# A change to a kernel

A Trainium2 kernel in Tile. Each change is traced through the code before it is run; then its result is given, and at the end why.

## The inputs

From the reference program:

~~~python
D_MODEL = 1024
BATCH = 1
SEQ = 2048
DEPTH = 2
HEAD_DIM = 64
N_HEADS = D_MODEL // HEAD_DIM
MEM_LEN = 256
MEM_HEADS = 4
SB_HEADS = (N_HEADS - MEM_HEADS) // 2
DIFF_HEADS = (N_HEADS - MEM_HEADS) // 2
DIFF_QK_DIM = HEAD_DIM // 2
DIFF_V_DIM = 2 * DIFF_QK_DIM
SWA_Q_HEADS = N_HEADS - MEM_HEADS
SWA_KV_HEADS = SWA_Q_HEADS // 4
SWA_GROUP = SWA_Q_HEADS // SWA_KV_HEADS
WINDOW = 128
BLOCK = 128
ROPE_THETA = 500000.0
ROPE_FRACTION = 4
MIX_WIDTH = N_HEADS * HEAD_DIM
DEEPNORM_ALPHA = (2 * DEPTH) ** 0.25
DEEPNORM_BETA = (8 * DEPTH) ** -0.25
LN_EPS = 1e-5
NEG_BIG = -1e30
N_EVEN = (DEPTH + 1) // 2
N_ODD = DEPTH // 2
EVEN_WIDTHS = (SB_HEADS * HEAD_DIM, SB_HEADS * HEAD_DIM, SB_HEADS * HEAD_DIM,
               DIFF_HEADS * 2 * DIFF_QK_DIM, DIFF_HEADS * 2 * DIFF_QK_DIM, DIFF_HEADS * DIFF_V_DIM,
               MEM_HEADS * HEAD_DIM, MIX_WIDTH)
EVEN_VALUE_SLOTS = (2, 5)
ODD_VALUE_SLOTS = (2,)
EVEN_IN = sum(EVEN_WIDTHS)
ODD_IN = sum(ODD_WIDTHS)
def setup_inputs(seed: int = 0) -> dict:
    key = jax.random.key(seed)
    ks = jax.random.split(key, 16)
    def nrm(k, shape, std):
        return std * jax.random.normal(k, shape, jnp.float32)
    fan = D_MODEL ** -0.5
    x = nrm(ks[0], (BATCH, SEQ, D_MODEL), 1.0)
    mem = nrm(ks[1], (BATCH, MEM_LEN, D_MODEL), 1.0)
    offsets = jax.random.randint(ks[2], (BATCH, 1), 0, 4096, dtype=jnp.int32)
    positions = offsets + jnp.arange(SEQ, dtype=jnp.int32)[None, :]
    memkv_scale = jnp.concatenate([jnp.ones((MEM_HEADS * HEAD_DIM,), jnp.float32),
                                   jnp.full((MEM_HEADS * HEAD_DIM,), DEEPNORM_BETA, jnp.float32)])
    out_std = MIX_WIDTH ** -0.5 * DEEPNORM_BETA
    return {
        'x': x,
        'mem': mem,
        'positions': positions,
        'w_in_even': nrm(ks[3], (N_EVEN, D_MODEL, EVEN_IN), fan) * _col_scale(EVEN_WIDTHS, EVEN_VALUE_SLOTS),
        'w_memkv_even': nrm(ks[4], (N_EVEN, D_MODEL, 2 * MEM_HEADS * HEAD_DIM), fan) * memkv_scale,
        'diff_lambda_even': nrm(ks[5], (N_EVEN, 4, DIFF_QK_DIM), 0.1),
        'diff_subln_even': 1.0 + nrm(ks[6], (N_EVEN, DIFF_V_DIM), 0.02),
        'w_out_even': nrm(ks[7], (N_EVEN, MIX_WIDTH, D_MODEL), out_std),
        'ln_g_even': 1.0 + nrm(ks[8], (N_EVEN, D_MODEL), 0.02),
        'ln_b_even': nrm(ks[9], (N_EVEN, D_MODEL), 0.02),
        'w_in_odd': nrm(ks[10], (N_ODD, D_MODEL, ODD_IN), fan) * _col_scale(ODD_WIDTHS, ODD_VALUE_SLOTS),
        'w_memkv_odd': nrm(ks[11], (N_ODD, D_MODEL, 2 * MEM_HEADS * HEAD_DIM), fan) * memkv_scale,
        'sinks_odd': nrm(ks[12], (N_ODD, SWA_Q_HEADS), 0.5),
        'w_out_odd': nrm(ks[13], (N_ODD, MIX_WIDTH, D_MODEL), out_std),
        'ln_g_odd': 1.0 + nrm(ks[14], (N_ODD, D_MODEL), 0.02),
        'ln_b_odd': nrm(ks[15], (N_ODD, D_MODEL), 0.02),
    }
def setup_inputs(seed=0):
    import zlib
    import numpy as np
    out = dict(_drawn_inputs(seed))
    spreads = {}
    factors = {'mem': 7.758,
     'w_memkv_even': 8.0,
     'diff_lambda_even': 8.0,
     'diff_subln_even': 8.0,
     'ln_g_even': 3.0,
     'ln_b_even': 2.848,
     'w_memkv_odd': 8.0,
     'sinks_odd': 64.0,
     'w_out_odd': 3.693,
     'ln_g_odd': 8.247,
     'ln_b_odd': 8.228}
    for name, (base, spread) in spreads.items():
        noise = np.random.default_rng([zlib.crc32(name.encode()), seed]).standard_normal(out[name].shape)
        drawn = base * np.exp(spread * noise) if base else spread * noise
        out[name] = jnp.asarray(drawn.astype(out[name].dtype))
    for name, factor in factors.items():
        out[name] = (out[name] * factor).astype(out[name].dtype)
    return out
~~~

## The kernel

This version passes the check below. Parts that the changes do not touch are left out, as marked.

~~~python
import math
from contextlib import ExitStack, contextmanager
import concourse.bass as bass
import concourse.tile as tile
from concourse import mybir
F32 = mybir.dt.float32
F32R = mybir.dt.float32r
BF16 = mybir.dt.bfloat16
I32 = mybir.dt.int32
AF = mybir.ActivationFunctionType
ALU = mybir.AluOpType
AX = mybir.AxisListType
S = 2048
D = 1024
P = 128
NB = S // P
TC = 512
NT = S // TC
NEG = -1e30
ALPHA = 4.0 ** 0.25
# ... lines 21 to 42 left out
class PinnedCore:
    def __init__(self, nc, tc, engines=("tensor", "vector", "scalar", "gpsimd")):
        for e in ("sync", "tensor", "vector", "scalar", "gpsimd"):
            setattr(self, e, Pinned(getattr(nc, e), tc) if e in engines else getattr(nc, e))
class Net:
    def __init__(self, ctx, tc, ins, out):
# ... lines 49 to 52 left out
        self.sb = ctx.enter_context(tc.tile_pool(name="sb", bufs=1))
        self.dr = ctx.enter_context(tc.tile_pool(name="dr", bufs=1, space=bass.MemoryType.DRAM))
        self.n = 0
        self.turns = {}
    def nm(self, base):
        self.n += 1
        return f"{base}_{self.n}"
    @contextmanager
    def phase(self, bufs, banks):
        old = getattr(self, "state", None)
        with ExitStack() as ctx:
# ... lines 64 to 71 stand in the diff
        width = {"big": 2048, "wo": 1024, "row": 2176, "ks": 2048, "ex": 2048,  "w": 1024, "rx": 1024, "gb": 1024, "kv": 2048, "cs": 1024, "vg": 1024}.get(tag, 512)
        n, pool = self.state[0][tag]
        return pool.tile([P, width] if shape is None else shape, dt, tag=tag, bufs=n, name=self.nm(tag))
    def psum(self, tag, shape=None):
        n, pool = self.state[1][tag]
        return pool.tile([P, 512] if shape is None else shape, F32, tag=tag, bufs=n, name=self.nm("ps" + tag))
    def tiny(self, w=8, dt=F32, tag="tiny", bufs=12):
        return self.sb.tile([P, w], dt, tag=tag, bufs=bufs, name=self.nm(tag))
    def dma(self, out, in_):
        out, in_ = (x.bitcast(F32) if x.dtype == F32R else x for x in (out, in_))
        self.nc.sync.dma_start(out, in_)
    def turn(self, key, pattern):
        k = self.turns.get(key, 0)
        self.turns[key] = k + 1
        return pattern[k % len(pattern)]
    def evac(self, out, in_, pattern="AV"):
        if self.turn(pattern, pattern) == "A":
            self.nc.scalar.copy(out, in_)
        else:
            self.nc.vector.tensor_copy(out, in_)
    def consts(self):
        nc, sb = self.nc, self.sb
        self.ident = sb.tile([P, P], F32, name="ident")
        self.dma(self.ident, self.i["consts"][0])
        self.identb = sb.tile([P, P], BF16, name="identb")
        nc.vector.tensor_copy(self.identb, self.ident)
        self.m_strict = sb.tile([P, P], BF16, name="m_strict")
        self.m_band = sb.tile([P, 2 * P], BF16, name="m_band")
        for k, dst in ((1, self.m_strict), (2, self.m_band[:, :P]), (3, self.m_band[:, P:])):
            t = self.t("c2")
# ... lines 102 to 111 left out
        nc.vector.tensor_copy(self.fold, self.ident[:, :64])
        nc.vector.tensor_add(self.fold, self.fold, self.ident[:, 64:])
        self.mhalf = sb.tile([P, 8], F32, name="mhalf")
        nc.vector.memset(self.mhalf, -0.5)
        dl = self.t("c2")
        self.dma(dl[:, :128], self.i["dl"].partition_broadcast(P))
        pr = self.t("c2")[:, :64]
# ... lines 119 to 122 left out
        ex = self.tiny(2)
        nc.scalar.activation(ex, sm, AF.Exp)
        self.nlam = sb.tile([P, 1], F32, name="nlam")
        nc.vector.tensor_sub(self.nlam, ex[:, 1:2], ex[:, 0:1])
# ... lines 127 to 132 left out
        self.sink = sb.tile([P, 12], F32, name="sink")
        self.dma(self.sink, self.i["sinks"].partition_broadcast(P))
    def rope_tables(self, k, sink):
        nc = self.nc
        for t in range(NT):
            posi = self.t("c2", I32)
# ... lines 139 to 151 left out
    def wtile(self, src):
        nc = self.nc
        raw = self.t("w")
        self.dma(raw, src)
        hi = self.t("w", F32R)
        lo = self.t("w", F32R)
# ... lines 158 to 160 left out
    def split(self, raw, tag):
        nc = self.nc
        hi, lo = self.t(tag, F32R), self.t(tag, F32R)
        nc.scalar.copy(hi, raw)
        nc.vector.tensor_sub(lo, raw, hi.bitcast(F32))
        return hi, lo
    def load_x(self, then):
        nc = self.nc
        self.xs = []
        for t in range(NT):
            row = []
            for h in range(2):
                hi, lo = self.t("big", F32R), self.t("big", F32R)
                n = 1024 if t or h else 512
                for c in range(0, 2048, n):
                    raw = self.t("w")[:, :n]
# ... lines 177 to 183 left out
    def xpart(self, t, c, k, sl=slice(0, 512)):
# ... lines 185 to 187 left out
        ps = self.psum("mm")
# ... lines 189 to 194 left out
    def spill_parts(self, ps, dst, t, scale=None):
        nc = self.nc
        hi = self.t("c2", F32R)
        lo = self.t("c2", F32R)
# ... lines 199 to 206 left out
    def rope(self, ps, cs, sn, shuf, t):
        nc = self.nc
        sl = slice(t * TC, (t + 1) * TC)
# ... lines 210 to 217 left out
    def layer1_proj(self):
        nc, dr = self.nc, self.dr
        W = self.i["we"]
# ... lines 221 to 230 left out
        self.om = dr.tile([2, P, S], F32, name="om")
        self.v1 = dr.tile([NB, P, 768], F32, name="v1")
        self.silu = [dr.tile([P, S], F32, name=f"silu{f}") for f in range(6)]
        self.m1 = dr.tile([8, P, S], F32, name="m1")
        self.mq = dr.tile([2, NT, P, 2, TC], F32R, name="mq")
# ... lines 236 to 241 left out
        next(kvs)
        rows = [18, 19, 1, 4, 2, 5]
        for t in range(NT):
            for w, dst in zip(ws, (self.sbq[0], self.sbk[0])):
                self.spill_parts(self.proj_t(w, t), dst, t)
            if t == 2:
                nxt = self.wtile(W[rows[0]])
            if t == 3:
                next(kvs)
        for k, dst in enumerate((0, 1, self.sbq[1], self.sbk[1], self.sbq[2], self.sbk[2])):
            w = nxt
            for t in range(NT):
                ps = self.proj_t(w, t)
                if k < 2:
                    q = self.t("c2")
                    nc.scalar.mul(q, ps, 0.125)
                    for hh in range(2):
                        qs = self.t("c2", F32R)
                        self.qstack_head(qs, q, hh)
                        self.dma(self.mq[dst, t, :, hh], qs)
                    next(tables)
                else:
                    self.spill_parts(ps, dst, t)
                    next(side)
                if t == 1:
                    nxt = self.wtile(W[rows[k + 1]]) if k < 5 else self.vtile(0)
                if t == 2 and k > 1 or t % 2 and k < 2 and k + t < 4:
                    next(kvs)
            if k == 1:
                side = self.memory(*self.mkv)
                kvs = self.memkv(self.i["wmo"], mem, False)
                next(kvs)
# ... lines 274 to 276 left out
        for _ in side:
            pass
        self.nc = plain
        self.ropes = [[self.t("w") for _ in range(2)] for _ in range(2)]
# ... lines 281 to 284 left out
        for p in range(3):
            for base, dst in ((9, self.dfq), (12, self.dfk)):
                w = nxt
                for t in range(NT):
                    if t == 2:
                        nxt = self.wtile(W[12 + p if base == 9 else 10 + p]) if base == 9 or p < 2 else None
                    r = self.rope(self.proj_t(w, t), *self.ropes[t // 2], SHUF_D, t % 2)
                    hi = self.t("c2", F32R)
                    lo = self.t("c2", F32R)
                    nc.scalar.copy(hi, r)
# ... lines 295 to 302 stand in the diff
            def store(t, ab, ang):
                nc.scalar.activation(ang, ang, AF.Sin)
                nc.scalar.activation(ab, ab, AF.Sin, bias=self.halfpi, scale=-1.0)
                self.dma(dst[0, :, t * TC:(t + 1) * TC], ab)
                self.dma(dst[1, :, t * TC:(t + 1) * TC], ang)
            return store
        yield from self.rope_tables(0, sink(self.rope1))
        yield from self.rope_tables(1, sink(self.rope2))
    def vtile(self, g):
        wv = []
        for c in range(0, 8, 4):
            raw, hi, lo = self.t("w", F32, [P, 4, 256]), self.t("w", F32R, [P, 4, 256]), self.t("w", F32R, [P, 4, 256])
            self.dma(raw, self.i["wv"][g, :, c:c + 4, :])
            self.nc.scalar.copy(hi, raw)
            self.nc.gpsimd.tensor_sub(lo, raw, hi.bitcast(F32))
            wv.append((hi, lo))
        return wv
    def values(self, g, ws, side):
        nc = self.nc
        wv = ws[0]
        for b in range(NB):
            ps = self.psum("mm")
            k = 0
            for c in range(8):
                for x_, w_ in ((0, 0), (0, 1), (1, 0)):
                    lhs = self.xpart(b // 4, c, x_, slice((b % 4) * P, (b % 4 + 1) * P))
                    nc.tensor.matmul(ps[:, :256], lhs, wv[c // 4][w_][:, c % 4, :], start=(k == 0), stop=(k == 23))
                    k += 1
            v = self.t("c2")
            self.evac(v[:, :256], ps[:, :256])
            self.dma(self.v1[b, :, 256 * g:256 * g + 256], v[:, :256])
            if b % 3 == 2:
                next(side, None)
            if b == 8:
                ws[0] = self.vtile(g + 1) if g < 2 else self.wtile(self.i["we"][9])
    def dup_parts(self, hi, lo, src, hh):
        nc = self.nc
        me, ot = slice(64 * hh, 64 * hh + 64), slice(64 - 64 * hh, 128 - 64 * hh)
        nc.scalar.copy(hi[me], src[me])
        nc.vector.tensor_sub(lo[me], src[me], hi[me].bitcast(F32))
        nc.scalar.copy(hi[ot], hi[me].bitcast(F32))
        nc.vector.tensor_copy(lo[ot], lo[me].bitcast(F32))
    def load_mem(self):
        mem = [self.t("w", F32, [P, 4, 256]) for _ in range(2)]
# ... lines 347 to 349 left out
    def memkv(self, W, mem, keep):
# ... lines 351 to 353 left out
        def load(f):
            w = self.t("w", F32, [P, 8, P])
            self.dma(w, W[f].rearrange("p (c f) -> p c f", c=8))
            return w
        nxt = load(0)
        for f in range(4):
            yield
            w, nxt = nxt, load(f + 1) if f < 3 else None
            if f < 2:
                ps = self.psum("mm")
# ... lines 364 to 366 left out
                for hh in range(2):
                    h_ = m[:, hh] if keep else self.t("c2", F32R, [P, 2, 256])
# ... lines 369 to 382 left out
    def tblocks(self, blocks, pattern="AV"):
        ps = self.psum("tp")
# ... lines 385 to 390 left out
    def softmax_pair(self, z, e, n0, sink=False):
# ... lines 392 to 420 left out
    def load_qstack(self, src, t):
        qs = self.t("qs", F32R, [P, 2, 2, 512])
# ... lines 423 to 428 left out
    def stick_breaking(self):
        nc = self.nc
        for p in range(3):
            if p == 0:
                qs = self.load_qstack(self.sbq[p], NT - 1)
# ... lines 434 to 441 left out
            for t in range(NT - 1, -1, -1):
                if p or t < NT - 1:
                    qs = self.load_qstack(self.sbq[p], t)
                sl = self.load_silu(self.silu[p], t)
                pv = self.psum("pv")
                for qi in range(3, -1, -1):
# ... lines 448 to 453 left out
                    for c in range(qb // 4, -1, -1):
# ... lines 455 to 457 left out
                        for hh in range(2):
# ... lines 459 to 466 left out
                            nc.scalar.activation(w[:, :m], z[:, :m], AF.Sigmoid, scale=0.125)
                            nc.scalar.activation(z[:, :m], z[:, :m], AF.Sigmoid, scale=-0.125)
# ... lines 469 to 473 left out
                            eng = nc.gpsimd if self.turn("mul", "PPPPV") == "P" else nc.vector
                            eng.tensor_mul(w[:, :m], w[:, :m], prr[:, lo:hi])
                            ws.append(w)
                        wT = [self.tblocks([w[:, j * P:(j + 1) * P] for j in range(m // P)]) for w in ws]
                        for j in range(m // P):
                            blk = c * 4 + j
                            for hh in range(2):
                                nc.tensor.matmul(pv[64 * hh:64 * hh + 64, qcol], vp[:, blk, 64 * hh:64 * hh + 64],
                                                 wT[hh][:, j * P:(j + 1) * P],
                                                 start=(hi == n and j == 0), stop=(c == 0 and j == m // P - 1))
                mt = self.t("c2")
                nc.vector.tensor_mul(mt, pv, sl)
                self.dma(self.m1[p, :, t * TC:(t + 1) * TC], mt)
    def differential(self):
        nc = self.nc
        self.nc = PinnedCore(nc, self.tc)
# ... lines 490 to 492 left out
        exps, pend, tail = [], [], []
        for c in range(NT - 1, -1, -1):
            self.load_dk(0, c)
        for c in range(NT):
# ... lines 497 to 500 left out
        def mixed(a, b):
            order = sorted([((i + 0.5) / len(a), 0, i) for i in range(len(a))] + [((i + 0.5) / len(b), 1, i) for i in range(len(b))])
            return [(a, b)[k][i] for _, k, i in order]
        def take(steps, k):
            for f in steps[:k]:
                f()
            del steps[:k]
        self.load_dq(0, 0, 0)
        for s in range(-2, len(units) + 1):
            scores, new = self.diff_scores(units[s + 2], rows) if s + 2 < len(units) else ([[]] * 4, [])
            mix = self.diff_mix(units[s + 1], rows) if 0 <= s + 1 < len(units) else [[]] * 4
            turns = self.diff_values(units[s], rows, tail) if 0 <= s < len(units) else []
            rest = tail[:]
            tail.clear()
            for b in range(4):
# ... lines 516 to 524 left out
                del exps[:2]
                beats += HEAD if s < 0 else 1
                n = max(0, int(total * beats / (4 * (len(units) + 2 * HEAD) * FILL)) - total + len(fill))
                work = mixed(work, fill[:n])
                del fill[:n]
                steps = mixed(scores[b], mix[b])
                if len(scores[b]) == 5 and mix[b]:
                    steps = scores[b][:2] + mix[b][:1] + scores[b][2:3] + mix[b][1:2] + scores[b][3:4] + mix[b][2:] + scores[b][4:]
                for f in mixed(steps, work):
                    f()
# ... lines 535 to 543 stand in the diff
            self.dma(k_[32 * g:32 * g + 32], self.dfk[p][g // 2, :, c * 512:c * 512 + 512].rearrange("(h r) t -> r h t", h=4))
        self.dk[p, c] = k_
    def load_dv(self, p, c):
        v = self.t("vc", F32, [P, 4, P])
        self.dma(v, self.v1[4 * c:4 * c + 4, :, 384 + p * P:384 + (p + 1) * P].rearrange("b k f -> k b f"))
        self.dv[p, c] = v
    def load_dq(self, p, k, h):
        for w in range(2):
            qs = self.t("qs", F32R, [P, 4, 256])
            lo = (k if w else 3 - k) * TC + 256 * (h if w else 1 - h)
            for g in range(4):
                self.dma(qs[32 * g:32 * g + 32], self.dfq[p][g % 2, :, lo:lo + 256].rearrange("(h r) t -> r h t", h=4))
            self.dq[p, k, h, w] = qs
    def diff_parts(self, unit):
        p, k, j = unit
        hi = 4 * (3 - k) + 3 - j
        return ((hi, 3 - k, 3 - j, (hi + 1) * P, 0), (4 * k + j, k, j, (4 * k + j + 1) * P, (hi + 1) * P))
    def diff_scores(self, unit, rows):
        p, k, j = unit
        scale = 32 ** -0.5
        parts = self.diff_parts(unit)
        def begin():
            if j == 0:
                self.dsum[p, k] = self.tiny(16, tag="s0", bufs=2)
# ... lines 568 to 573 left out
        def chunk(hc, w, c):
# ... lines 575 to 577 left out
            if c == 0 and w == 0:
                if hc == 0:
                    begin()
                rows[unit][0].append((self.t("row"), self.tiny(8, tag="mn", bufs=8)))
# ... lines 582 to 592 left out
            nc.vector.tensor_scalar(e[:, col + lo:col + hi], z[:, :m], -scale, before, ALU.mult, ALU.min,
                                    accum_out=mn[:, c:c + 1])
            if w and c == 0:
                first, k_ = rows[unit][0][hc][1], (parts[0][3] + 511) // 512
                nc.vector.tensor_reduce(first[:, :1], first[:, :k_], AX.X, ALU.min)
# ... lines 598 to 600 left out
        def exps(hc, w):
# ... lines 602 to 606 left out
            self.nc.scalar.activation(e[:, col:col + n], e[:, col:col + n], AF.Exp, bias=mn[:, 4 * w + (w and n > 512):4 * w + (w and n > 512) + 1], scale=-1.0, accum_out=acc)
        order = [(w, c) for w in range(2) for c in range((parts[w][3] + 511) // 512)]
        return ([[lambda hc=hc, w=w, c=c: chunk(hc, w, c) for w, c in order] for hc in range(4)],
                [lambda hc=hc, w=w: exps(hc, w) for hc in range(4) for w in range(2)])
    def diff_mix(self, unit, rows):
# ... lines 612 to 622 left out
        def mix(hh):
# ... lines 624 to 627 left out
            sl = slice(n, 17 * P)
            self.nc.vector.scalar_tensor_tensor(x[:, sl], y[:, sl], cf[hh][:, 1:2], x[:, sl], ALU.mult, ALU.add)
# ... lines 630 to 632 left out
    def diff_values(self, unit, rows, tail):
        p, k, j = unit
        parts = self.diff_parts(unit)
        def turn(w, c, hh, wT):
            qb, t, qi, n, col = parts[w]
            if j == 0 and c == 0 and hh == 0:
                self.dsl[p, t] = self.load_silu(self.silu[3 + p], t)
            lo, hi = col + c * 512, col + min(n, c * 512 + 512)
            wT.append(self.tblocks([rows[unit][0][2 * hh][0][:, b:b + P] for b in range(lo, hi, P)], EVAC_C))
        def product(w, c, half, wT):
            qb, t, qi, n, col = parts[w]
            nch = (n + 511) // 512
            if j == 0 and c == 0 and half == 0:
                self.dpv[p, t] = self.psum("pv")
            pv = self.dpv[p, t]
            for i in range(2 * half, min(2 * half + 2, qb + 1 - 4 * c)):
                for hh in range(2):
                    self.nc.tensor.matmul(pv[64 * hh:64 * hh + 64, qi * P:(qi + 1) * P], self.dv[p, c][:, i, 64 * hh:64 * hh + 64],
                                          wT[hh][:, i * P:(i + 1) * P], start=(c == 0 and i == 0), stop=(4 * c + i == qb))
            if j == 3 and c == nch - 1 and half:
                self.diff_norm(p, t, self.dsum[p, k][:, 8 * w:8 * w + 8], pv, tail)
# ... lines 654 to 657 left out
        for w in (1, 0):
            for c in range((parts[w][3] + 511) // 512):
                wT = []
                out.append(([lambda w=w, c=c, hh=hh, wT=wT: turn(w, c, hh, wT) for hh in range(2)],
                            [lambda w=w, c=c, half=half, wT=wT: product(w, c, half, wT) for half in range(2)]))
        return out
    def diff_norm(self, p, t, s0, pv, tail):
        uT = self.t("c2")
        self.nc.scalar.copy(uT, pv)
        x = {}
        def turn():
# ... lines 669 to 675 stand in the diff
            x["sq"] = self.t("c2")
            self.nc.scalar.activation(x["sq"], x["u"], AF.Square)
        def sums():
            v, t0 = self.tiny(8), self.tiny(8)
            self.nc.vector.reduce_sum(v, x["sq"].rearrange("p (h d) -> p h d", d=64), axis=AX.X)
            self.nc.vector.scalar_tensor_tensor(t0, s0, EPS, s0, ALU.mult, ALU.mult)
            self.nc.vector.scalar_tensor_tensor(v, v, 1.0 / 64, t0, ALU.mult, ALU.add)
            x["v"] = v
        def power():
            self.nc.gpsimd.tensor_tensor(x["v"], x["v"], self.mhalf, ALU.pow)
            u = x["u"].rearrange("p (h d) -> p h d", d=64)
            self.nc.gpsimd.tensor_mul(u, u, x["v"].unsqueeze(2).to_broadcast([P, 8, 64]))
        def back():
# ... lines 689 to 701 stand in the diff
        wo, raws, parts, res = {}, {}, {}, {}
        blocks = [(h, tb) for h in range(2) for tb in range(NB - 1, -1, -1)]
        def wload(h, k):
            raws[k] = self.t("rx", F32, [P, 512])
            self.dma(raws[k], i["woute"][tiles[k], :, 512 * h:512 * h + 512])
        def wsplit(k):
            w = self.t("wo", F32R, [P, 2, 512])
            self.nc.scalar.copy(w[:, 0, :], raws[k])
            self.nc.gpsimd.tensor_sub(w[:, 1, :], raws[k], w[:, 0, :].bitcast(F32))
            wo[k] = w
        def load(f):
            if f < len(blocks):
                h, tb = blocks[f]
                m = self.t("mp", F32, [P, 5, P])
                for k, (a, b) in ((0, (0, 3)), (3, (6, 8))):
                    self.dma(m[:, k:k + b - a], self.m1[a:b, :, tb * P:(tb + 1) * P].rearrange("f p t -> p f t"))
                parts[f] = m
        def resid(f):
            h, tb = blocks[f]
            res[f] = self.t("rx", F32, [P, 512])
            self.dma(res[f], i["x"][tb, :, 512 * h:512 * h + 512])
        def split(f):
            if f < len(blocks):
                m = parts[f]
                mh, ml = self.t("mp", F32R, [P, 5, P]), self.t("mp", F32R, [P, 5, P])
                self.nc.scalar.copy(mh, m)
                self.nc.gpsimd.tensor_sub(ml, m, mh.bitcast(F32))
                parts[f] = mh, ml
        def products(f, c):
            if c == 0:
                res["ps"] = self.psum("mm")
            for k, (a, b) in enumerate(((0, 0), (0, 1), (1, 0))):
                self.nc.tensor.matmul(res["ps"], parts[f][a][:, c, :], wo[c][:, b, :], start=(c == 0 and k == 0), stop=(c == 4 and k == 2))
        def finish(f):
            h, tb = blocks[f]
            self.nc.vector.scalar_tensor_tensor(res[f], res[f], ALPHA, res["ps"], ALU.mult, ALU.add)
            self.dma(self.rp[tb, :, 512 * h:512 * h + 512], res[f])
        for f in range(len(blocks)):
            h, tb = blocks[f]
            if tb == NB - 1:
                steps = [lambda h=h: wload(h, 0), lambda h=h: wload(h, 1)]
                for k in range(5):
                    steps.append(lambda k=k: wsplit(k))
                    if k < 3:
                        steps.append(lambda h=h, k=k: wload(h, k + 2))
                if f == 0:
                    steps = [lambda: load(0)] + steps + [lambda: split(0), lambda: load(1)]
                yield steps
            yield ([lambda f=f: resid(f), lambda f=f: split(f + 1)] + [lambda f=f, c=c: products(f, c) for c in range(5)]
                   + [lambda f=f: load(f + 2), lambda f=f: finish(f)])
    def memory(self, mk, mv):
        chunks = [(f, t) for f in range(2) for t in range(NT)]
# ... lines 754 to 758 left out
        e, wT, pv = {}, {}, {}
        cols = [slice(qi * P, (qi + 1) * P) for qi in range(4)]
        for u in range(34):
            if u > 1:
                k, qi = (u - 2) // 4, (u - 2) % 4
                f, t = chunks[k]
                if qi == 0:
                    pv[k] = self.psum("pv")
                self.mem_values(wT[u - 2], cols[qi], mv[:, :, f * P:(f + 1) * P], pv[k])
                if qi == 3:
                    o = self.t("c2")
                    self.evac(o, pv[k])
                    self.dma(self.om[f, :, t * TC:(t + 1) * TC], o)
            if 0 < u < 33:
                wT[u - 1] = self.mem_turn(e[u - 1])
# ... lines 774 to 778 left out
            yield
    def load_wo(self, wsrc, tiles, tag, cols=slice(0, 1024)):
        w = []
        n = cols.stop - cols.start
        for c in tiles:
            raw = self.t("rx", F32, [P, n])
            self.dma(raw, wsrc[c, :, cols])
            wt = self.t(tag, F32R, [P, 2, n])
            self.nc.scalar.copy(wt[:, 0, :], raw)
            self.nc.gpsimd.tensor_sub(wt[:, 1, :], raw, wt[:, 0, :].bitcast(F32))
            w.append(wt)
        return w
    def m_block(self, msrc, spans, tb):
        n = sum(b - a for a, b in spans)
        m, mh, ml = self.t("mp", F32, [P, n, P]), self.t("mp", F32R, [P, n, P]), self.t("mp", F32R, [P, n, P])
        k = 0
        for a, b in spans:
            self.dma(m[:, k:k + b - a], msrc[a:b, :, tb * P:(tb + 1) * P].rearrange("f p t -> p f t"))
            k += b - a
        self.nc.scalar.copy(mh, m)
        self.nc.gpsimd.tensor_sub(ml, m, mh.bitcast(F32))
        return mh, ml
    def out_mm(self, mp, w, hs):
        ps = self.psum("mm")
        n = len(w)
        k = 0
        for c in range(n):
            for a, b in ((0, 0), (0, 1), (1, 0)):
                self.nc.tensor.matmul(ps, mp[a][:, c, :], w[c][:, b, hs], start=(k == 0), stop=(k == 3 * n - 1))
                k += 1
        return ps
    def out_part(self, w, msrc, spans, xres, dst, tb, cols):
        nc = self.nc
        mp = self.m_block(msrc, spans, tb)
        n = cols.stop - cols.start
        r = self.t("rx", F32, [P, n])
# ... lines 815 to 826 stand in the diff
            st = self.tiny(12, tag="st", bufs=2)
            for h in range(2):
                hs = slice(h * 512, h * 512 + 512)
                ps = self.out_mm(mp, w, hs)
                if alpha is None:
                    nc.vector.tensor_add(r[:, hs], r[:, hs], ps)
                else:
                    nc.vector.scalar_tensor_tensor(r[:, hs], r[:, hs], alpha, ps, ALU.mult, ALU.add)
                nc.vector.bn_stats(st[:, 6 * h:6 * h + 6], r[:, hs])
            mvr = self.tiny(2)
            nc.vector.bn_aggr(mvr, st.rearrange("p (a s) -> p a s", a=2))
            rs = self.tiny(1)
            nc.gpsimd.tensor_scalar_add(rs, mvr[:, 1:2], EPS)
            nc.gpsimd.tensor_tensor(rs, rs, self.mhalf[:, :1], ALU.pow)
            nb = self.tiny(1)
            nc.vector.scalar_tensor_tensor(nb, mvr[:, 0:1], -1.0, rs, ALU.mult, ALU.mult)
# ... lines 843 to 865 stand in the diff
        self.nc.gpsimd.tensor_sub(qs[ot], src[me], qs[me].bitcast(F32))
    def qstack_from(self, src):
        qs = self.t("qs", F32R, [P, 2, 512])
        for hh in range(2):
            self.qstack_head(qs[:, hh, :], src, hh)
        return qs
    def rope2_chunk(self, ps, t, scale, n=P):
        nc = self.nc
        sl = slice(t * TC, (t + 1) * TC)
        cs = self.t("cs", F32, [P, 2, 512])
        self.dma(cs[:n], self.rope2[:, :n, sl].rearrange("k p t -> p k t"))
        q = self.t("c2")
        nc.scalar.mul(q[:n], ps[:n], scale)
        sw = self.t("c2")
        nc.vector.stream_shuffle(sw[:n], q[:n], SHUF_S)
        nc.gpsimd.tensor_mul(q[:n], q[:n], cs[:n, 0, :])
        nc.gpsimd.tensor_mul(sw[:n], sw[:n], cs[:n, 1, :])
        nc.gpsimd.tensor_add(q[:n], q[:n], sw[:n])
        return q
    def load_silu(self, src, t):
        sl = self.t("sl")
        self.dma(sl, src[:, t * TC:(t + 1) * TC])
        return sl
    def swa_scores(self, qb, head, qs, qcol, ks):
# ... lines 890 to 893 left out
        lo = n0 + qb % 4 * P
        for hh in range(2):
            nc.tensor.matmul(z[:, hh, n0:], self.identb, self.m_band[:, n0:], start=True, stop=False)
            for k in range(2):
                nc.tensor.matmul(z[:, hh, n0:], qs[:, hh, qcol], ks[:, k, lo:lo + 256 - n0], start=False, stop=(k == 1))
        nc.vector.tensor_copy(z[:, :, ns], self.sink[:, head:head + 2])
# ... lines 900 to 904 left out
    def swa_values(self, qb, wT, qcol, vg, pv):
        nb = 2 - (qb == 0)
        for i in range(nb):
            blk = qb - nb + 1 + i
            for hh in range(2):
                j = hh * nb + i
                self.nc.tensor.matmul(pv[64 * hh:64 * hh + 64, qcol], vg[blk // 4][:, blk % 4, :], wT[:, j * P:(j + 1) * P],
                                      start=(i == 0), stop=(i == nb - 1))
    def gates(self, W, dst, om=None, m1=None, order=None):
        nc = self.nc
        ws = {}
        for f, t in order or [(f, t) for f in range(8) for t in range(NT)]:
            if f not in ws:
                ws[f] = self.wtile(W[f])
            sl = slice(t * TC, (t + 1) * TC)
            ps = self.proj_t(ws[f], t)
            sg = self.t("c2")
            nc.scalar.activation(sg, ps, AF.Sigmoid)
            nc.vector.tensor_mul(sg, ps, sg)
            if om is not None and f >= 6:
                o = self.t("c2")
                self.dma(o, om[f - 6, :, sl])
                nc.vector.tensor_mul(sg, sg, o)
# ... lines 928 to 933 stand in the diff
        self.v2 = [dr.tile([NT, P, 256], F32, name=f"v2_{g}") for g in range(3)]
        for g in range(3):
            w = self.wtile(self.i["wo"][g])
            for t in t_order:
                sl = slice(t * TC, (t + 1) * TC)
                ps = self.proj_t(w, t)
                vt = self.t("c2")
                nc.vector.tensor_copy(vt[:64], ps[64:])
                r = self.rope2_chunk(ps, t, 1.0, 64)
                hi, lo = self.t("c2", F32R), self.t("c2", F32R)
                nc.scalar.copy(hi[:64], r[:64])
                nc.vector.tensor_sub(lo[:64], r[:64], hi[:64].bitcast(F32))
                self.dma(self.k2[g][:, 0, sl], hi[:64])
                self.dma(self.k2[g][:, 1, sl], lo[:64])
                tp = self.psum("tp")
                for j in range(4):
                    nc.tensor.transpose(tp[:, j * 64:(j + 1) * 64], vt[:64, j * P:(j + 1) * P], self.ident[:64, :64])
                v = self.t("c2")
                nc.vector.tensor_copy(v[:, :256], tp[:, :256])
                self.dma(self.v2[g][t], v[:, :256])
    def layer2(self):
        nc = self.nc
# ... lines 956 to 962 stand in the diff
            return wts[f]
        def queries(i):
            f, t = order[i]
            got = {}
            def part(n):
                if n == 0:
                    got["ps"] = self.psum("mm")
# ... lines 970 to 972 left out
                        self.nc.tensor.matmul(got["ps"], w[a][:, c, :], self.xpart(t, c, b), start=(c == 0 and k == 0),
                                              stop=(c == 7 and k == 2))
                if n == 3:
                    if f < 6:
                        q = self.rope2_chunk(got["ps"], t, 0.125)
                    else:
                        q = self.t("c2")
# ... lines 980 to 984 left out
        def load_k(i):
            f, t = order[i]
            if f < 6:
                ks[f, t] = self.t("kc", F32R, [P, 2, 640])
# ... lines 989 to 991 left out
            elif i % 4 == 0:
                ks[f] = self.t("kc", F32R, [P, 2, 2, 256])
                self.dma(ks[f], self.mk2[f - 6])
        def load_v(i):
            f, t = order[i]
            if f < 6:
                vs[f, t] = self.t("vg", F32, [P, 4, 64])
                self.dma(vs[f, t], self.v2[f // 2][t].rearrange("p (j d) -> p j d", j=4))
            elif i % 4 == 0:
                vs[f] = self.t("vg", F32, [P, 2, P])
                self.dma(vs[f], self.mv2[:, :, (f - 6) * P:(f - 5) * P])
            sls[i] = self.load_silu(self.silu2[f], t)
        cols = [slice(qi * P, (qi + 1) * P) for qi in range(4)]
# ... lines 1005 to 1009 left out
        for u in range(128 + 4):
            while fill and fill[0][0] <= u:
                fill.pop(0)[1]()
            if u % 4 == 0 and u < 124:
                load_k(u // 4 + 1)
            if u > 3:
                i, qi = (u - 4) // 4, (u - 4) % 4
                f, t = order[i]
                if qi == 0:
                    pvs[i] = self.psum("pv")
                if f < 6:
                    v = {t_: vs.get((f, t_)) for t_ in (t - 1, t)}
                    self.swa_values(4 * t + qi, wTs.pop(u - 4), cols[qi], v, pvs[i])
# ... lines 1023 to 1029 stand in the diff
                f, t = order[(u - 3) // 4]
                wTs[u - 3] = self.swa_turn(4 * t + (u - 3) % 4, es.pop(u - 3)) if f < 6 else self.mem_turn(es.pop(u - 3))
            if u < 128:
                i, qi = u // 4, u % 4
                f, t = order[i]
                if f < 6:
                    es[u] = self.swa_scores(4 * t + qi, 2 * f, qss[i], cols[qi], ks[f, t])
                else:
                    es[u] = self.mem_scores(qss[i], cols[qi], ks[f])
            if u % 4 == 3 and u < 124:
                load_v(u // 4 + 1)
        self.nc = nc
    def run(self):
        nc, dr, i = self.nc, self.dr, self.i
        with self.phase({"big": 16, "w": 13, "c2": 9, "mv": 2}, {"mm": 3, "z": 2, "tp": 2, "pv": 1}):
            self.layer1_proj()
# ... lines 1046 to 1075 stand in the diff
        net.run()
    return net
def layout(inputs):
    import numpy as np
    a = {k: np.asarray(v) for k, v in inputs.items()}
    def tiles(w):
# ... lines 1082 to 1084 left out
    we, wo = a["w_in_even"][0], a["w_in_odd"][0]
    cq, ck, cv, cm, cg = (wo[:, s:e] for s, e in ((0, 768), (768, 960), (960, 1152), (1152, 1408), (1408, 2432)))
# ... lines 1087 to 1095 left out
    return {
        "x": np.ascontiguousarray(x.reshape(NB, P, D)),
        "xT": np.ascontiguousarray(x.reshape(NT, TC, 2, 4, P).transpose(0, 2, 4, 3, 1).reshape(NT, 2, P, 2048)),
# ... lines 1099 to 1104 left out
        "wo": tiles(np.concatenate([kv, cq, cm, cg], 1)),
# ... lines 1106 to 1110 left out
        "woute": np.ascontiguousarray(a["w_out_even"][0].reshape(8, P, D)),
        "wouto": np.ascontiguousarray(a["w_out_odd"][0].reshape(8, P, D)),
        "ln_ge": np.ascontiguousarray(a["ln_g_even"][0]),
        "ln_be": np.ascontiguousarray(a["ln_b_even"][0]),
        "ln_go": np.ascontiguousarray(a["ln_g_odd"][0]),
        "ln_bo": np.ascontiguousarray(a["ln_b_odd"][0]),
    }
def kernel(**inputs):
# ... lines 1119 to 1122 left out
    for name, arr in layout(inputs).items():
        arrays[f"in_{name}_dram"] = arr
        args[name] = nc.dram_tensor(f"in_{name}_dram", arr.shape, mybir.dt.from_np(arr.dtype), kind="ExternalInput").ap()
    out = nc.dram_tensor("out_0_dram", (NB, P, D), F32, kind="ExternalOutput").ap()
# ... lines 1127 to 1130 left out
~~~

## The check

Each version is built for the chip and then run in the instruction-level simulator with its race detector on. The run must end, and the outputs must be finite and agree with the reference within bounds. A version can fail by a data race, a semaphore race, a deadlock, NaN or inf, wrong values, a read of memory that it has not written, or a refusal by the build. The simulator fills memory that was never written with NaN and refuses most reads of bytes that still belong to an earlier tile. Tile gives a tile its slot at its first write; tiles of one tag take their slots in the order in which the code first writes them, while other ready work may be reordered; a deadlock over slots is found when the kernel is built.

## Change 1, to the kernel above

~~~diff
--- before.py
+++ after.py
@@ -64,8 +64,11 @@
             pools = {}
             for k, n in bufs.items():
                 pools[k] = n, ctx.enter_context(self.tc.tile_pool(name=self.nm("p" + k), bufs=1, reuse_waits="tile"))
-            ps = ctx.enter_context(self.tc.tile_pool(name=self.nm("pp"), bufs=1, space=bass.MemoryType.PSUM, reuse_waits="tile"))
-            self.state = ({**(old[0] if old else {}), **pools}, {k: (n, ps) for k, n in banks.items()})
+            if banks:
+                ps = ctx.enter_context(self.tc.tile_pool(name=self.nm("pp"), bufs=1, space=bass.MemoryType.PSUM, reuse_waits="tile"))
+                banks = {k: (n, ps) for k, n in banks.items()}
+            old = old or ({}, {})
+            self.state = ({**old[0], **pools}, {**old[1], **banks})
             yield
         self.state = old
     def t(self, tag, dt=F32, shape=None):
@@ -295,8 +298,9 @@
                     nc.gpsimd.tensor_sub(lo, r, hi.bitcast(F32))
                     self.dma(dst[p][0, :, t * TC:(t + 1) * TC], hi)
                     self.dma(dst[p][1, :, t * TC:(t + 1) * TC], lo)
-        self.gates(W[20:28], self.silu, self.om, self.m1,
-                   [(f, t) for f in range(6) for t in range(NT)] + [(f, t) for t in range(NT) for f in (6, 7)])
+        for _ in self.gates(W[20:28], self.silu, self.om, self.m1,
+                            [(f, t) for f in range(6) for t in range(NT)] + [(f, t) for t in range(NT) for f in (6, 7)]):
+            pass
     def rope_all(self):
         nc = self.nc
         def sink(dst):
@@ -535,9 +539,9 @@
                 exps += new[2 * b:2 * b + 2]
                 take(rest, -(-len(rest) // (4 - b)))
         take(pend, 9)
-        take(tail, 99)
         take(fill, len(fill))
         self.nc = nc
+        return tail
     def load_dk(self, p, c):
         k_ = self.t("kc", F32R, [P, 4, 512])
         for g in range(4):
@@ -669,7 +673,6 @@
             x["tp"] = self.psum("tp")
             for j in range(4):
                 self.nc.tensor.transpose(x["tp"][:, j * P:(j + 1) * P], uT[:, j * P:(j + 1) * P], self.ident)
-        def copy():
             x["u"] = self.t("c2")
             self.nc.scalar.copy(x["u"], x["tp"])
         def square():
@@ -689,13 +692,12 @@
             x["tb"] = self.psum("tp")
             for j in range(4):
                 self.nc.tensor.transpose(x["tb"][:, j * P:(j + 1) * P], x["u"][:, j * P:(j + 1) * P], self.ident)
-        def scale():
             mt = self.t("c2")
             self.nc.vector.scalar_tensor_tensor(mt, x["tb"], self.subg, self.dsl[p, t], ALU.mult, ALU.mult)
             self.dma(self.m1[3 + p, :, t * TC:(t + 1) * TC], mt)
         def nothing():
             pass
-        tail.extend([turn, copy, square, sums, power, nothing, nothing, back, scale])
+        tail.extend([turn, nothing, square, sums, power, nothing, nothing, back])
     def filler(self):
         i = self.i
         tiles = (0, 1, 2, 6, 7)
@@ -815,12 +817,12 @@
         self.dma(r, xres[tb, :, cols])
         nc.vector.scalar_tensor_tensor(r, r, ALPHA, self.out_mm(mp, w, slice(0, n)), ALU.mult, ALU.add)
         self.dma(dst[tb, :, cols], r)
-    def out_proj(self, w, msrc, spans, res, alpha, lng, lnb, sink):
+    def out_proj(self, w, msrc, spans, res, alpha, lng, lnb, tbs):
         nc = self.nc
         g, b = self.t("gb"), self.t("gb")
         self.dma(g, lng.partition_broadcast(P))
         self.dma(b, lnb.partition_broadcast(P))
-        for tb in range(NB - 1, -1, -1):
+        for tb in tbs:
             mp = self.m_block(msrc, spans, tb)
             r = self.t("rx")
             self.dma(r, res[tb])
@@ -843,23 +845,56 @@
             nc.scalar.activation(r, r, AF.Identity, bias=nb, scale=rs)
             nc.gpsimd.tensor_mul(r, r, g)
             nc.vector.tensor_add(r, r, b)
-            sink(tb, r)
-    def x2_sink(self):
-        nc = self.nc
+            yield tb, r
+    def join(self, tail):
+        nc, i = self.nc, self.i
+        self.nc = PinnedCore(nc, self.tc, ("tensor",))
         self.x2 = self.dr.tile([NB, P, D], F32, name="x2")
-        self.xraw = {}
-        def sink(tb, r):
+        order = (3, 0, 2, 1)
+        last = order[-1]
+        tbs = [4 * t + q for t in order for q in range(3, -1, -1)]
+        xs, raws = {}, {}
+        w = self.load_wo(i["woute"], (3, 4, 5), "big")
+        raws[0] = self.t("big")
+        blocks = self.out_proj(w, self.m1, ((3, 6),), self.rp, None, i["ln_ge"], i["ln_be"], tbs)
+        def turn(tb, r):
             self.dma(self.x2[tb], r)
             t, q = tb // 4, tb % 4
+            sl = slice(q * P, (q + 1) * P)
             for h in range(2):
-                if (t, h) not in self.xraw:
-                    self.xraw[t, h] = self.t("ex" if (t, h) == (0, 1) else "big")
-                raw = self.xraw[t, h].rearrange("p (c t) -> p c t", c=4)
                 ps = self.psum("tp")
                 for j in range(4):
-                    nc.tensor.transpose(ps[:, j * P:(j + 1) * P], r[:, (4 * h + j) * P:(4 * h + j + 1) * P], self.ident)
-                nc.scalar.copy(raw[:, :, q * P:(q + 1) * P], ps.rearrange("p (c t) -> p c t", c=4))
-        return sink
+                    self.nc.tensor.transpose(ps[:, j * P:(j + 1) * P], r[:, (4 * h + j) * P:(4 * h + j + 1) * P], self.ident)
+                view = [ps.rearrange("p (c t) -> p c t", c=4)]
+                if t == last:
+                    if h not in raws:
+                        raws[h] = self.t("ex")
+                    nc.scalar.copy(raws[h].rearrange("p (c t) -> p c t", c=4)[:, :, sl], view[0])
+                else:
+                    if (t, h) not in xs:
+                        xs[t, h] = self.t("big", F32R), self.t("big", F32R)
+                    hi, lo = (x.rearrange("p (c t) -> p c t", c=4)[:, :, sl] for x in xs[t, h])
+                    nc.scalar.copy(hi, view[0])
+                    nc.vector.tensor_sub(lo, view[0], hi.bitcast(F32))
+        ready = []
+        for k in range(NB):
+            ready.append(next(blocks))
+            for f in tail[:3]:
+                f()
+            del tail[:3]
+            if len(ready) > 2:
+                turn(*ready.pop(0))
+        self.xs = [[xs.get((t, h)) for h in range(2)] for t in range(NT)]
+        gates = self.gates(i["wo"][11:19], self.silu2, order=[(f, t) for t in order for f in range(2)])
+        for k in range(6):
+            next(gates)
+            if ready:
+                turn(*ready.pop(0))
+                if not ready:
+                    self.xs[last] = [self.split(raws[h], "big") for h in range(2)]
+        for _ in gates:
+            pass
+        self.nc = nc
     def qstack_head(self, qs, src, hh):
         me, ot = slice(64 * hh, 64 * hh + 64), slice(64 - 64 * hh, 128 - 64 * hh)
         self.nc.scalar.copy(qs[me], src[me])
@@ -928,6 +963,7 @@
                 self.dma(m1[f, :, sl], sg)
             else:
                 self.dma(dst[f][:, sl], sg)
+            yield
     def layer2_kv(self, t_order):
         nc, dr = self.nc, self.dr
         self.k2 = [dr.tile([64, 2, S], F32R, name=f"k2_{g}") for g in range(3)]
@@ -956,7 +992,7 @@
         self.nc = PinnedCore(nc, self.tc, ("tensor",))
         W = self.i["wo"]
         wts, qss, sls, es, wTs, pvs, ks, vs = {}, {}, {}, {}, {}, {}, {}, {}
-        order = [(f, t) for f in range(7) for t in range(NT)] + [(7, t) for t in range(NT - 1, -1, -1)]
+        order = [(f, t) for f in range(7) for t in range(NT)] + [(7, t) for t in (3, 0, 2, 1)]
         def weights(f):
             if f not in wts:
                 wts[f] = self.wtile(W[3 + f])
@@ -1023,7 +1059,7 @@
                 else:
                     self.mem_values(wTs.pop(u - 4), cols[qi], vs[f], pvs[i])
                 if qi == 3:
-                    mt = self.t("c2")
+                    mt = self.t("mt")
                     nc.vector.tensor_mul(mt, pvs.pop(i), sls.pop(i))
                     self.dma(self.m2[f, :, t * TC:(t + 1) * TC], mt)
             if 2 < u < 131:
@@ -1046,30 +1082,28 @@
         with self.phase({"kv": 6, "qs": 2, "row": 5, "wb": 6, "wT": 6, "sl": 2, "c2": 2}, {"z": 4, "tp": 3, "pv": 1}):
             self.stick_breaking()
         self.rp = dr.tile([NB, P, D], F32, name="rp")
-        with self.phase({"wo": 5, "mp": 5, "rx": 2, "row": 9, "c2": 3, "sl": 2, "wT": 4, "vc": 4, "qs": 4, "kc": 6},
-                        {"mm": 1, "z": 3, "tp": 2, "pv": 2}):
-            self.differential()
         self.silu2 = [dr.tile([P, S], F32, name=f"silu2_{f}") for f in range(8)]
         self.m2 = dr.tile([8, P, S], F32, name="m2")
-        with self.phase({"big": 16}, {}):
-            with self.phase({"ex": 1}, {}):
-                with self.phase({"mp": 6, "rx": 6, "gb": 2}, {"mm": 4, "tp": 4}):
-                    w = self.load_wo(i["woute"], (3, 4, 5), "big")
-                    self.out_proj(w, self.m1, ((3, 6),), self.rp, None, i["ln_ge"], i["ln_be"], self.x2_sink())
-                with self.phase({"w": 6, "c2": 8, "cs": 2}, {"mm": 6, "tp": 2}):
-                    xs = {t: [self.split(self.xraw[t, h], "big") for h in range(2)] for t in range(NT - 1, -1, -1)}
-                    self.xs = [xs[t] for t in range(NT)]
-                    first = [(f, t) for t in range(NT - 1, -1, -1) for f in range(2)]
-                    self.gates(i["wo"][11:19], self.silu2, order=first)
-                    self.layer2_kv(range(NT))
-                    self.gates(i["wo"][11:19], self.silu2, order=[(f, t) for f in range(2, 8) for t in range(NT)])
-            with self.phase({"sl": 2, "vg": 4, "wT": 3, "e": 4, "kc": 2, "c2": 4, "qs": 2, "cs": 2, "w": 5},
-                            {"mm": 2, "z": 2, "tp": 2, "pv": 2}):
-                self.layer2()
-        with self.phase({"rx": 6, "mp": 8, "big": 8, "gb": 2}, {"mm": 8}):
-            w = self.load_wo(i["wouto"], range(8), "big")
-            self.out_proj(w, self.m2, ((0, 8),), self.x2, ALPHA, i["ln_go"], i["ln_bo"],
-                          lambda tb, r: self.dma(self.out[tb], r))
+        with self.phase({"c2": 3, "sl": 2}, {}):
+            with self.phase({"wo": 5, "mp": 5, "rx": 2, "row": 9, "wT": 4, "vc": 4, "qs": 4, "kc": 6},
+                            {"mm": 1, "z": 3, "tp": 2, "pv": 2}):
+                tail = self.differential()
+            with self.phase({"big": 16}, {}):
+                with self.phase({"w": 4, "c2": 2}, {"mm": 5, "tp": 3}):
+                    with self.phase({"ex": 1, "mp": 6, "rx": 5, "gb": 2}, {}):
+                        self.join(tail)
+                    with self.phase({"w": 5, "c2": 8, "cs": 2}, {}):
+                        self.layer2_kv(range(NT))
+                        for _ in self.gates(i["wo"][11:19], self.silu2, order=[(f, t) for f in range(2, 8) for t in range(NT)]):
+                            pass
+                with self.phase({"vg": 4, "wT": 3, "e": 4, "kc": 2, "mt": 1, "qs": 2, "cs": 2, "w": 5},
+                                {"mm": 2, "z": 2, "tp": 2, "pv": 2}):
+                    self.layer2()
+            with self.phase({"mp": 8, "rx": 6, "big": 8, "gb": 2}, {"mm": 8}):
+                w = self.load_wo(i["wouto"], range(8), "big")
+                tbs = [4 * t + q for t in (3, 0, 2, 1) for q in range(3, -1, -1)]
+                for tb, r in self.out_proj(w, self.m2, ((0, 8),), self.x2, ALPHA, i["ln_go"], i["ln_bo"], tbs):
+                    self.dma(self.out[tb], r)
 def build(tc, ins, out):
     with ExitStack() as ctx:
         net = Net(ctx, tc, ins, out)
~~~

### Trace

1. Inventory of the diff, in order.
- `phase`: opens a PSUM pool only when `banks` is non-empty, and merges the banks with the enclosing ones.
- Layer 1 call of `gates`: the generator is drained by a `for`.
- `differential`: drops `take(tail, 99)` and returns `tail`.
- `diff_norm`: `copy` is merged into `turn` and `scale` into `back`, so the tail is 8 entries per norm.
- `out_proj`: takes `tbs` and yields `tb, r`.
- `x2_sink` is replaced by `join`: tags big, ex, rx, mp, gb, w, c2 and banks mm, tp.
- `gates` gains a `yield`.
- `layer2`: the order for f = 7 becomes (3, 0, 2, 1), and its output tile uses tag `mt`.
- `run`: phases are nested anew, with outer c2 3 and sl 2, and w 4 for `join`.

2. `phase`. At top level `old` becomes `({}, {})`, and that is restored on exit, so the next top-level phase merges nothing. The phase of `join` passes `{}` and inherits mm 5 and tp 3, which is 8 banks. The differential phase (1+3+2+2 = 8) closes earlier, and the layer2 phase (2+2+2+2 = 8) opens after the mm 5/tp 3 phase has closed. PSUM never exceeds 8 banks.

3. SBUF space, in KiB per partition. Differential: wo 20, mp 12.5, rx 4, row 76.5, wT 8, vc 8, qs 16, kc 48, c2 6, sl 4, giving 203, unchanged by the move of c2 and sl. Join: outer 10, big 128, w 16, c2 4, ex 8, mp 6×1.5 = 9, rx 20, gb 8, giving 203. That equals the differential phase, beside the same `sb` pool. The kv phase is 10+128+20+20+16+8 = 202. Layer2 trades one c2 slot for one mt slot (c2 4 becomes c2 3 plus mt 1), so its total is unchanged. Space closes.

4. Do the leftover tail closures use dead tiles? `uT` comes from c2 and `self.dsl` from sl, and both pools now belong to the outer phase, which also spans `join`. `s0` is in `sb`. `x["u"]`, `x["sq"]` and `mt` are requested inside `join` from its own 2-slot c2. u and sq occupy two slots; sq is last read in `sums`, so `mt` can take its slot. A second norm then takes slots whose readers are already traced. Closed by `with self.phase({"c2": 3, "sl": 2}, {})`.

5. Is m1 read before the tail writes it? The `units` definition is left out. `diff_parts` pairs t = 3-k with t = k, so a last unit with k = 1 writes t = 2 and t = 1. The tail then holds at most 16 entries, taken 3 per block: 3, 6, 9, 12, 15, 16, finished after block index 5. Blocks 0-3 read t = 3, 4-7 read t = 0, and index 8 is the first for t = 2. The write precedes the read in code order, provided that k = 1 comes last, which the starting `self.load_dq(0, 0, 0)` suggests. `rp` is completed by `take(fill, len(fill))`.

6. Tag big in `join`. `load_wo` takes 3, `raws[0]` takes 1, and xs for t = 3, 0, 2 take 12: 16 in all. `raws[1]` is in ex. The final splits need 4: three slots come from the weights, whose last matmul is in block 15, and the fourth from `raws[0]`, last read by the h = 0 subtraction. This closes without a cycle.

7. Tag rx with 5 slots. Three raws precede the r tiles. Then `ready` holds at most 3 tiles before `turn(*ready.pop(0))` releases one. It fits. After the loop 14 blocks are turned and 2 remain. Gates steps 0 and 1 turn those, and `self.xs[last]` is set at step 1. Gates steps 0 to 5 cover t = 3, 0, 2 for f = 0, 1, so t = 1 is read only after `self.xs[1]` exists.

8. Tag w in `join`. The lookup `n, pool = self.state[0][tag]` gives 4, from `{"w": 4, "c2": 2}`; the inner phase `{"ex": 1, "mp": 6, "rx": 5, "gb": 2}` adds no w. The gates order is (0,3), (1,3), (0,0), (1,0), (0,2), (1,2), (0,1), (1,1). `wtile` requests `raw = self.t("w")`, `hi = self.t("w", F32R)` and `lo = self.t("w", F32R)`. Are 4 slots enough?
- f = 0: raw0 in slot A, hi0 in B, lo0 in C.
- f = 1: raw1 in D, and hi1 takes A once raw0 is finished.
- lo1 needs a fifth slot. B and C hold hi0 and lo0, which (0,0), (0,2) and (0,1) still read. A holds hi1.
- D holds raw1. The computation lines of `wtile` are left out, but lo is the remainder of raw after hi, as in `split`: `nc.vector.tensor_sub(lo, raw, hi.bitcast(F32))`. The instruction that first writes lo1 would therefore read raw1, and D cannot be free by then.
The removed phase had w 6, which held all five.

9. Could the scheduler escape by finishing f = 0 first, releasing B and C? `self.nc = PinnedCore(nc, self.tc, ("tensor",))` is set before the generator body starts. The pinning class is partly left out, so test it without pinning. Group (1,3) cannot finish without lo1, so its mm bank stays held, and its `sg` cannot be written. Tag c2 is first written in code order, so sg of (0,0) and every later one is blocked behind sg of (1,3). No later mm tile is evacuated.
The mm tiles are also first written in order: (1,3), (0,0), (1,0), (0,2), (1,2) fill the 5 banks at most. Group (0,1), the last reader of hi0 and lo0, needs a sixth. B and C therefore stay held even without pinning. With pinned tensor order the cycle is shorter: (1,3) waits for lo1, lo1 waits for (0,1), and (0,1) stands behind (1,3).

10. Correction of a possible reading of step 8: the w 5 of the following phase does not help. `with self.phase({"w": 5, "c2": 8, "cs": 2}, {})` opens after `join` returns, with separate pools. Inside `join`, the `next(gates)` calls and `for _ in gates` together drain all 8 pairs while w is still 4.

11. Remaining places. Layer 1's gates are properly drained. `layer2_kv` loads one weight triple at a time per g, and 5 slots suffice. In `layer2`, c2 3 carries q and sw of `rope2_chunk`, and `mt` has one slot that the DMA releases. The last output loop drains its generator and reads m2 and x2 for all 16 blocks. None of these shows a fault.

12. Weighing. The m1 order in step 5 depends on a left-out line but looks sound. The w shortage depends only on `wtile` forming lo from raw, and it closes a slot cycle on every schedule: lo1 against hi0/lo0. Such a cycle is found while the kernel is built, before any value is computed. The forecast is a deadlock over the w slots.

Verdict before the run: it deadlocks (chance of passing: 5 in 100).

### Result

The version deadlocked.

~~~text
DeadlockException: Deadlock detected!
Tile w_3767_17936 (needed by I-17938, InstTensorTensor from kernel.py::162) is waiting for a slot of tag 'w' of pool 'pw_3534' (bufs=4); all of that tag's slots are held by w_3759_17887, w_3760_17888, w_3765_17933, w_3766_17935.
If the tiles on a line above must be live at the same time, raise bufs= for their tag or give some of them another tag.
  line 1161, in kernel: with tile.TileContext(nc, schedule_with_timeline_sim=True) as tc:
~~~

## Trying a fix

Step 8 found this fault. In the message w_3767 is lo1, refused by bufs=4 of pool pw_3534; w_3759 and w_3760 are hi0 and lo0, w_3765 is raw1, w_3766 is hi1. The repair tried here supplies five w slots to `join`.

~~~diff
--- before.py
+++ after.py
@@ -1090,8 +1090,8 @@
                 tail = self.differential()
             with self.phase({"big": 16}, {}):
-                with self.phase({"w": 4, "c2": 2}, {"mm": 5, "tp": 3}):
-                    with self.phase({"ex": 1, "mp": 6, "rx": 5, "gb": 2}, {}):
+                with self.phase({"w": 5, "c2": 2}, {"mm": 5, "tp": 3}):
+                    with self.phase({"ex": 1, "mp": 6, "rx": 4, "gb": 2}, {}):
                         self.join(tail)
-                    with self.phase({"w": 5, "c2": 8, "cs": 2}, {}):
+                    with self.phase({"c2": 8, "cs": 2}, {}):
                         self.layer2_kv(range(NT))
                         for _ in self.gates(i["wo"][11:19], self.silu2, order=[(f, t) for f in range(2, 8) for t in range(NT)]):
~~~

Five slots hold hi0, lo0, raw1, hi1 and lo1. Giving up one rx slot keeps `join` at 203 KiB; three r tiles are live in `ready`, so four slots suffice. The kv phase inherits the five w slots and falls to 186 KiB instead of rising to 206. The remaining risk is a later fault that the deadlock hid, such as three c2 slots in `layer2` with left-out lines. Chance of passing: 82 in 100.

The patched version passed the check.

The run confirms that five w slots and four rx slots let the kernel build and pass; the patched version was not run on a chip. It cures the fault without undoing the change. It gives up one rx buffer and the separate w pool of the kv phase, whose first weights now wait for slots of `join`. No run tested the three edits singly. Another arrangement, not run, is to take w out of the middle phase and give the inner phase around `join` `"w": 5` and `"rx": 4`: `join` then also counts 203 KiB, and the kv phase keeps its own w pool at 186 KiB.

## Why change 1 failed

The deciding rule is Tile's: a slot is given at a tile's first write and held until its last reader. Two weight pairs plus the raw tile that is still needed to form the last lo make five. The removed phase had `"w": 6`, which covered the same alternation of f = 0 and f = 1 in its list `first`.

On a chip. The build stops while the instructions are being ordered, so no program exists and nothing reaches a chip.

The trace in hindsight. Step 8 decided it, and the recount bears its slot list out. It inferred from `split` how `wtile` forms lo, since those lines are left out; the blocked InstTensorTensor supports the inference. Step 9's case without pinning rested on the left-out body of `proj_t` and is not run. Step 5 assumed the order of `units`. The patched version keeps the tail order, the big and m1 arrangements and the inner 2-slot c2 of step 4, and it passes, which settles those doubts for the simulator. It runs with 4 rx slots where step 7 counted on 5, so the fifth was spare. Step 3's 202 KiB for the kv phase counts both w pools, so a fifth slot in the outer pool alone would have raised it to 206; with one shared pool it is 186.

To carry over. When a change regroups pool phases and lowers a tag's slot count, find the point where the most tiles of that tag must be live at once, temporaries included. Here that is one resident hi/lo pair, the hi and lo of the second pair, and the raw tile that is still needed to form the last lo. Before raising a count in an outer phase, add up every inner phase that it also spans.
